# A change to a kernel

A Trainium2 kernel in raw Bass. Each change is traced through the code before it is run; then its result is given, and at the end why.

## The inputs

From the reference program:

~~~python
D_MODEL = 1024
BATCH = 1
SEQ = 1024
DEPTH = 2
DEC_BATCH = 1
DEC_SEQ = 1024
PAST_LEN = 128
N_GROUPS = 4
GROUP_W = D_MODEL // N_GROUPS
HEAD_DIM = 64
CONV_A_W = 3
MLA_HEADS = GROUP_W // HEAD_DIM
MLA_NOPE = 64
MLA_ROPE = 32
MLA_V = GROUP_W // MLA_HEADS
MLA_Q_RANK = 3 * D_MODEL // 16
MLA_KV_RANK = D_MODEL // 8
ROPE_THETA = 10000.0
CONV_C_W = 31
SWA_HEADS = GROUP_W // HEAD_DIM
SWA_KV_HEADS = 2
SWA_G = SWA_HEADS // SWA_KV_HEADS
WINDOW = 128
BLOCK = 128
N_BUCKETS = 32
MAX_DIST = 128
EPS = 1e-6
NEG = -1e30
IN_SIZES = (
    GROUP_W, GROUP_W, GROUP_W, GROUP_W,
    MLA_Q_RANK, MLA_KV_RANK, MLA_ROPE, GROUP_W,
    GROUP_W, GROUP_W, GROUP_W,
    SWA_HEADS * HEAD_DIM, SWA_KV_HEADS * HEAD_DIM,
    SWA_KV_HEADS * HEAD_DIM, GROUP_W,
)
IN_WIDTH = sum(IN_SIZES)
kernel_name = "hybrid_parallel_group_encoder"
_drawn_inputs = setup_inputs
def setup_inputs(seed: int = 0) -> dict:
    key = jax.random.key(seed)
    ks = jax.random.split(key, 20)
    f = jnp.float32
    nrm = lambda k, shape, sc: jax.random.normal(k, shape, f) * sc
    return {
        "x_prompt": jax.random.normal(ks[0], (BATCH, SEQ, D_MODEL), f),
        "x_sample": jax.random.normal(ks[1], (DEC_BATCH, DEC_SEQ, D_MODEL), f),
        "g_pre": 1.0 + nrm(ks[2], (DEPTH, D_MODEL), 0.01),
        "g_post": 1.0 + nrm(ks[3], (DEPTH, D_MODEL), 0.01),
        "w_in": nrm(ks[4], (DEPTH, D_MODEL, IN_WIDTH), D_MODEL ** -0.5),
        "w_out": nrm(ks[5], (DEPTH, N_GROUPS * GROUP_W, D_MODEL), (N_GROUPS * GROUP_W) ** -0.5),
        "conv_a_w": nrm(ks[6], (DEPTH, CONV_A_W, GROUP_W), CONV_A_W ** -0.5),
        "conv_a_b": nrm(ks[7], (DEPTH, GROUP_W), 0.01),
        "mla_g_q": 1.0 + nrm(ks[8], (DEPTH, MLA_Q_RANK), 0.01),
        "mla_w_q_up": nrm(ks[9], (DEPTH, MLA_Q_RANK, MLA_HEADS * (MLA_NOPE + MLA_ROPE)), MLA_Q_RANK ** -0.5),
        "mla_g_kv": 1.0 + nrm(ks[10], (DEPTH, MLA_KV_RANK), 0.01),
        "mla_w_kv_up": nrm(ks[11], (DEPTH, MLA_KV_RANK, MLA_HEADS * (MLA_NOPE + MLA_V)), MLA_KV_RANK ** -0.5),
        "conf_w_dw": nrm(ks[12], (DEPTH, CONV_C_W, GROUP_W), CONV_C_W ** -0.5),
        "conf_b_dw": nrm(ks[13], (DEPTH, GROUP_W), 0.01),
        "conf_ln_g": 1.0 + nrm(ks[14], (DEPTH, GROUP_W), 0.01),
        "conf_ln_b": nrm(ks[15], (DEPTH, GROUP_W), 0.01),
        "conf_w_pw": nrm(ks[16], (DEPTH, GROUP_W, GROUP_W), GROUP_W ** -0.5),
        "swa_sink": nrm(ks[17], (DEPTH, SWA_HEADS), 0.5),
        "rel_bias": nrm(ks[18], (N_BUCKETS, SWA_HEADS), 0.5),
    }
def setup_inputs(seed=0):
    import zlib
    import numpy as np
    out = dict(_drawn_inputs(seed))
    spreads = {}
    factors = {'g_post': 5.161,
     'conv_a_b': 5.527,
     'mla_g_q': 8.0,
     'mla_g_kv': 8.0,
     'conf_b_dw': 4.748,
     'conf_ln_g': 7.963,
     'conf_ln_b': 8.0,
     'swa_sink': 64.0}
    for name, (base, spread) in spreads.items():
        noise = np.random.default_rng([zlib.crc32(name.encode()), seed]).standard_normal(out[name].shape)
        drawn = base * np.exp(spread * noise) if base else spread * noise
        out[name] = __import__('jax').numpy.asarray(drawn.astype(out[name].dtype))
    for name, factor in factors.items():
        out[name] = (out[name] * factor).astype(out[name].dtype)
    return out
~~~

## The kernel

This version passes the check below. Parts that the changes do not touch are left out, as marked.

~~~python
import math
from contextlib import ExitStack
import numpy as np
import concourse.bass as bass
from concourse import mybir
F32 = mybir.dt.float32
F32R = mybir.dt.float32r
ACT = mybir.ActivationFunctionType
ALU = mybir.AluOpType
AX = mybir.AxisListType
P = 128
D = 1024
T = 1024
L = 2
S = 2
KD = D // P
NT = T // P
HALF = 512
GW = D // 4
HD = 64
HEADS = GW // HD
NOPE, ROPE = 64, 32
QR, KVR = 3 * D // 16, D // 8
TAPS_A, TAPS_C = 3, 31
PAD_C = (TAPS_C - 1) // 2
BUCKETS, WINDOW, MAX_DIST = 32, 128, 128
EPS = 1e-6
NEG = -1e30
EARLY = 4
B_SCALE = (NOPE + ROPE) ** -0.5
D_SCALE = HD ** -0.5
CHUNKS = ["dq0", "dq1", "dk", "dv", "dg0", "dg1",
# ... lines 33 to 35 left out
C = {name: n for n, name in enumerate(CHUNKS)}
NC = len(CHUNKS)
LATER = ["pw0", "pw1", "bcast_kv", "dv_t", "bv0", "bv1", "rope", "rope_sw",
# ... lines 39 to 41 left out
RAW = CHUNKS[:16] + ["w_pw"] + CHUNKS[16:] + ["w_q", "w_kv"] + [f"w_out{k}" for k in range(KD)]
POS = {name: n for n, name in enumerate(RAW)}
RAWS = 3
STATS = 3
XS = 4
XP = 2
TH = ["dg0", "dg1", "cvb0", "cvb1", "cg0", "cg1", "ag0", "ag1", "bg0", "cz0", "cz1", "bg1"]
TH = {name: n + 1 for n, name in enumerate(TH)}
CAT = {"ag0": 0, "ag1": 1, "bg0": 2, "bg1": 3, "cg0": 4, "cg1": 5, "dg0": 6, "dg1": 7}
P_AW, P_AB = 0, 2 * TAPS_A
P_CW = P_AB + 2
P_CB = P_CW + 2 * TAPS_C
P_LG, P_LB = P_CB + 2, P_CB + 4
P_GQ, P_GKV = P_CB + 6, P_CB + 8
P_SINK = P_GKV + 1
P_N = P_SINK + HEADS
NB = HEADS * NT
W_OUT_AT = {NB * 5 // 8 + 2 * k: k for k in range(EARLY)}
class Chain:
    def __init__(self, eng, sem):
        self.eng, self.sem, self.n = eng, sem, 0
    def add(self, ins):
        self.n += 1
        ins.then_inc(self.sem, 1)
        return self.n
    def wait(self, n=None):
        n = self.n if n is None else n
        if n > 0:
            self.eng.wait_ge(self.sem, n)
def build(nc, x, w_in, w_out, w_q, w_kv, w_pw, par, g_pre, g_post, rel_bias, onehot, band, rope, y):
    with ExitStack() as ctx:
        base = nc.sbuf_base
        top = [(base + 63) // 64 * 64]
        def region(kb):
            at = top[0]
            top[0] += int(kb * 1024)
            assert top[0] <= nc.sbuf_usable_end, (top[0], nc.sbuf_usable_end)
            return at
        def at(name, shape, dt, addr):
            return nc.alloc_sbuf_tensor_at(name, shape, dt, offset=addr)
        def sem(name):
            return ctx.enter_context(nc.semaphore(name))
# ... lines 84 to 94 left out
        r_pw = region(4)
# ... lines 96 to 98 left out
        K = 1024
# ... lines 100 to 105 left out
        Pd = at("Pd", [P, 2, 2, 384], F32, r_big + 40 * K)
# ... lines 107 to 127 left out
        UP = T + 2 * PAD_C + 2
# ... lines 129 to 142 left out
        small = [r_small]
        def sm(name, cols, dt=F32, rows=P):
            t = at(name, [rows, cols], dt, small[0])
            small[0] += (4 * cols + 31) // 32 * 32
            assert small[0] <= top[0]
            return t
        ident = sm("ident", P)
# ... lines 150 to 159 left out
        rsq = sm("rsq", NT)
        ngs = sm("ngs", HEADS)
        oss = sm("oss", NT)
        ors = sm("ors", NT)
        dmx = sm("dmx", 4)
        dnm = sm("dnm", 4)
        des = sm("des", 4)
        dsm = sm("dsm", 4)
        dex = sm("dex", 4)
        drc = sm("drc", 4)
        bmx = sm("bmx", NB)
        bnb = sm("bnb", NB)
        bsm = sm("bsm", NB)
        brc = sm("brc", NB)
        tmpD = at("tmpD", [P, 2, P], F32, r_pw)
        tmpB = at("tmpB", [P, 2, 256], F32, r_pw)
        rbB = at("rbB", [P, 2, 256], F32, r_pw + 2 * K)
        junk = at("junk", [P, D], F32, r_b + 8 * K)
        oh = at("oh", [BUCKETS, 512], F32, r_cat)
        rb = at("rb", [BUCKETS, HEADS], F32, r_cat + 2 * K)
        bandT = at("bandT", [HEADS, 512], F32, r_cat + 4 * K)
        bvec = at("bvec", [HEADS, 512], F32, r_cat + 6 * K)
        ps = ctx.enter_context(nc.psum_tensor("ps", [P, 8, 512], F32))
        vec_dram = nc.dram_tensor("bias_by_distance", (HEADS, P, 512), F32, kind="Internal")
        p_ld, p_st, p_rd, p_id, p_mm, p_bv = (sem(n) for n in ("p_ld", "p_st", "p_rd", "p_id", "p_mm", "p_bv"))
        with nc.Block() as block:
            @block.gpsimd
            def _(pool):
                pool.memset(ident[:, :], 0.0).then_inc(p_id, 1)
                pool.memset(ones[:, :], 1.0)
                pool.memset(expo[:, :], -0.5)
                pool.wait_ge(p_id, 1)
                pool.affine_select(out=ident[:, :], in_=ident[:, :], compare_op=ALU.not_equal, fill=1.0,
                                   base=0, pattern=[[-1, P]], channel_multiplier=1).then_inc(p_id, 1)
            @block.sync
            def _(sp):
# ... lines 196 to 199 left out
                sp.wait_ge(p_bv, 1)
                sp.dma_start(vec_dram.ap(), bvec[:, :].unsqueeze(1).broadcast_to([HEADS, P, 512])).then_inc(p_st, 16)
                sp.wait_ge(p_st, 16)
                sp.dma_start(bias[:, :, :], bass.AP(vec_dram, P - 1, [[511, P], [512 * P, HEADS], [1, 384]])
                             ).then_inc(p_rd, 16)
                for n in range(XP):
                    sp.dma_start(xp[:, n, :], x[0, n * P:(n + 1) * P, :]).then_inc(p_rd, 16)
                sp.dma_start(gpre[:, :], g_pre[0:1].broadcast_to([P, D])).then_inc(p_rd, 16)
                for i in range(RAWS):
                    sp.dma_start(raw[:, i, :], w_in[0, i]).then_inc(p_rd, 16)
# ... lines 210 to 212 left out
            def _(pe):
                pe.wait_ge(p_ld, 48)
                pe.matmul(ps[0:HEADS, 0, :], rb[:, :], oh[:, :], start=True, stop=True).then_inc(p_mm, 1)
            @block.vector
            def _(dve):
                dve.wait_ge(p_mm, 1)
                dve.tensor_tensor(bvec[:, :], ps[0:HEADS, 0, :], bandT[:, :], ALU.add).then_inc(p_bv, 1)
        names = ("next_ld gpost_ld sq_ok rs_ok xn_ok xt_ok hhi hlo whi wlo ch_done th_ok th_used "
                 "pads_ok own_dve own_act own_pool conv_own conv_ok st_cp mcol_ok xc_ok xsq_ok cvar_ok crs_ok y_ok "
                 "chi_ok clo_ok st_b bsq_ok bstat_ok brs_ok dst_hi dst_lo vd_hi vd_lo lat_hi lat_lo kr_ok "
                 "ke_hi ke_lo ko_ok zero_ok ds_mm ds_ok dm_ok de_ok dr_ok dp_ok dt_mm dpt_hi dpt_lo do_mm do_tmp do_ok "
                 "rbc_ok vb_hi vb_lo qr_ok qr_hi qr_lo kt_ok k_hi k_lo q_hi q_lo qrope_ok "
                 "bs_mm bm_ok be_ok br_ok bt_mm bpt_hi bpt_lo bo_mm bo_tmp bo_ok "
                 "chi2 clo2 o_mm osq_ok ovar_ok ors_ok o1_ok o2_ok "
                 "free0 free1").split()
        q = {n: sem(n) for n in names}
        x_ld = [sem(f"x_ld{i}") for i in range(XS)]
        y_st = [sem(f"y_st{i}") for i in range(XS)]
        w_ld = [sem(f"w_ld{i}") for i in range(RAWS)]
        per_pass = list(q.values()) + x_ld + y_st + w_ld
# ... lines 233 to 243 left out
        def x_tile(n):
            return xp[:, n, :] if n < XP else xs[:, (n - XP) % XS, :]
        def x_landed(n):
            return x_ld[(n - XP) % XS], 16 * ((n - XP) // XS + 1)
        def residual_landed(n):
            before = len([m for m in range(XP, NT) if (m - XP) % XS == n % XS])
            return x_ld[n % XS], 16 * (before + n // XS + 1)
        def free_at(name):
            s_, value = read_by[name]
            return q[s_], value
        def pair(c):
            return ps[:, 2 * (c % 2):2 * (c % 2) + 2, :].rearrange("p b n -> p (b n)")
        def chunk_ps(name):
            return pair(C[name])
        def keys(n):
            k0, k1 = max(0, n - 1), min(NT - 1, n + 1)
            return k0, k1 - k0 + 1, (k0 - n + 1) * P
        DU = [(n, kv) for n in range(NT) for kv in range(2)]
        CONV_STEPS = {C["cg0"] + i: t for i, t in enumerate(
            np.array_split(np.arange(TAPS_C), C["bq0"] - C["cg0"]))}
        with nc.Fori(0, L) as layer:
          with nc.Fori(0, S) as seq:
            with nc.Block() as block:
                @block.sync
                def _(sp):
                    lay = bass.ds(layer, 1)
                    sq_ = bass.ds(seq, 1)
                    def load_g(src, s_):
                        sp.dma_start(gvec[:, :], src[lay].broadcast_to([P, D])).then_inc(s_, 16)
                    def load_x(src, n, slot):
                        sp.dma_start(xs[:, slot, :], src[sq_, n * P:(n + 1) * P, :]
                                     .rearrange("o p d -> (o p) d")).then_inc(x_ld[slot], 16)
                    def load_norm(src):
                        for n in range(XP, NT):
                            if n >= XP + XS:
                                sp.wait_ge(q["xt_ok"], n - XS + 1)
                            load_x(src, n, (n - XP) % XS)
                    def prefetch(src, seq_, lay_):
                        for n in range(XP):
                            sp.dma_start(xp[:, n, :], src[seq_, n * P:(n + 1) * P, :].rearrange("o p d -> (o p) d")
                                         ).then_inc(q["next_ld"], 16)
                        sp.dma_start(gpre[:, :], g_pre[lay_].broadcast_to([P, D])).then_inc(q["next_ld"], 16)
                        for i in range(RAWS):
                            sp.dma_start(raw[:, i, :], w_in[lay_, i].rearrange("o p n -> (o p) n")
                                         ).then_inc(q["next_ld"], 16)
                        sp.dma_start(parT[:, :], par[lay_].rearrange("o p c -> (o p) c")).then_inc(q["next_ld"], 16)
# ... lines 290 to 313 left out
                    def residual(src):
                        for n in range(NT):
                            if n < XS:
                                sp.wait_ge(q["bs_mm"], NB)
                            else:
                                sp.wait_ge(y_st[n % XS], 16)
                            load_x(src, n, n % XS)
                            if n >= 1:
                                store(n - 1)
                    def store(n):
                        sp.wait_ge(q["o2_ok"], n + 1)
                        sp.dma_start(y[sq_, n * P:(n + 1) * P, :].rearrange("o p d -> (o p) d"),
                                     xs[:, n % XS, :]).then_inc(y_st[n % XS], 16)
# ... lines 327 to 343 left out
                def _(pe):
                    mm, tr = pe.matmul, pe.transpose
                    three = ((0, 0), (0, 1), (1, 0))
                    def x_transpose(n):
                        pe.wait_ge(q["xn_ok"], n + 1)
                        if n >= 2:
                            pe.wait_ge(q["hlo"], n - 1)
                        b = 4 + 2 * (n % 2)
                        for k in range(KD):
                            last = tr(ps[:, b + k // 4, k % 4 * P:(k % 4 + 1) * P],
                                      x_tile(n)[:, k * P:(k + 1) * P], ident[:, :])
                        last.then_inc(q["xt_ok"], 1)
                    def wait_pair(c):
                        if c >= 2:
                            pe.wait_ge(*free_at(by_number[c - 2]))
# ... lines 359 to 371 left out
                    def column_sums(bank, col, parts):
                        for n in range(NT):
                            for j, t in enumerate(parts):
                                last = mm(ps[:, bank, col + n:col + n + 1], t[:, n * P:(n + 1) * P],
                                          ones[0:t.shape[0], 0:1], start=(j == 0), stop=(j == len(parts) - 1))
                        return last
                    def spread(dst, src):
                        for n in range(NT):
                            last = tr(dst[:, n * P:(n + 1) * P], src[:, n:n + 1].broadcast_to([P, P]),
                                      ident[:, :])
                        return last
# ... lines 383 to 414 left out
                    for m in range(2):
# ... lines 416 to 425 left out
                        last.then_inc(q["ch_done"], 1)
                    pe.wait_ge(q["brs_ok"], 1)
                    wait_pair(C["bcast_kv"])
                    spread(chunk_ps("bcast_kv"), brs[:, NT:2 * NT]).then_inc(q["ch_done"], 1)
# ... lines 430 to 434 left out
                    def d_scores(u):
                        n, kv = DU[u]
                        k0, nk, _ = keys(n)
                        if u >= 2:
                            pe.wait_ge(q["ds_ok"], u - 1)
                        else:
                            pe.wait_ge(*free_at(("dv_t", "bcast_kv")[u]))
                        for g in range(2):
                            for part in range(2):
                                last = mm(ps[:, 2 * (u % 2) + g, 0:nk * P],
                                          Qst[:, 2 * kv + g, n * P:(n + 1) * P],
                                          Kst[:, kv, part, k0 * P:(k0 + nk) * P],
                                          start=(part == 0), stop=(part == 1))
                        last.then_inc(q["ds_mm"], 1)
                    def d_transpose(u):
                        n, kv = DU[u]
                        _, nk, _ = keys(n)
                        pe.wait_ge(q["dp_ok"], u + 1)
                        if u >= 1:
                            pe.wait_ge(q["dpt_lo"], u)
                        else:
                            pe.wait_ge(q["y_ok"], 2)
                        for b in range(nk):
                            for g in range(2):
                                last = tr(bank45[:, (2 * b + g) * P:(2 * b + g + 1) * P],
                                          Pd[:, u % 2, g, b * P:(b + 1) * P], ident[:, :])
                        last.then_inc(q["dt_mm"], 1)
                    def d_out(u):
                        n, kv = DU[u]
                        k0, nk, _ = keys(n)
                        pe.wait_ge(q["dpt_lo"], u + 1)
                        if u >= 2:
                            pe.wait_ge(q["do_ok"], u - 1)
                        for b in range(nk):
                            for part in range(2):
                                last = mm(ps[:, 6 + u % 2, 0:2 * P], Vd[:, k0 + b, kv, :, :],
                                          PTd[:, u % 2, part, b * 2 * P:(b + 1) * 2 * P],
                                          start=(b == 0 and part == 0), stop=(b == nk - 1 and part == 1))
                        last.then_inc(q["do_mm"], 1)
                    pe.wait_ge(q["dst_lo"], 8)
                    pe.wait_ge(q["vd_lo"], 1)
                    pe.wait_ge(q["bstat_ok"], 3)
                    NU = len(DU)
# ... lines 478 to 485 left out
                    for c, t0 in (("bv0", 0), ("bv1", NT // 2)):
                        pe.wait_ge(q["ds_ok"], NU)
                        wait_pair(C[c])
                        for i in range(NT // 2):
# ... lines 490 to 494 left out
                    def q_up(name, col):
                        c = C[name]
                        for kt, rows in ((0, P), (1, QR - P)):
                            for a, b in three:
                                for h in range(2):
                                    last = mm(ps[:, 2 * (c % 2) + h, :], wup[0:rows, a, kt, col:col + P],
                                              qlR[0:rows, kt, b, h * HALF:(h + 1) * HALF],
                                              start=(kt == 0 and (a, b) == (0, 0)),
                                              stop=(kt == 1 and (a, b) == (1, 0)))
                        last.then_inc(q["ch_done"], 1)
# ... lines 505 to 540 left out
                    def b_transpose(u):
                        pe.wait_ge(q["be_ok"], u + 1)
                        for half in range(2):
                            if u >= 1:
                                pe.wait_ge(q["bpt_lo"], 2 * u + half - 1)
                            else:
                                pe.wait_ge(q["dpt_lo"], NU)
                            for k in range(NT // 2):
                                col = half * HALF + k * P
                                last = tr(ps[:, 4 + half, k * P:(k + 1) * P], Pb[:, u % 2, col:col + P], ident[:, :])
                            last.then_inc(q["bt_mm"], 1)
# ... lines 552 to 596 left out
                def _(pool):
                    own = Chain(pool, q["own_pool"])
                    def rsqrt(dst, src, signal):
                        pool.tensor_tensor(dst, src, expo[:, 0:src.shape[1]], ALU.pow).then_inc(signal, 1)
                    for n in range(NT):
                        pool.wait_ge(q["sq_ok"], n + 1)
                        own.add(pool.tensor_scalar(ss[:, n:n + 1], ss[:, n:n + 1], 1.0 / D, EPS, ALU.mult, ALU.add))
                        own.wait()
                        rsqrt(rs[:, n:n + 1], ss[:, n:n + 1], q["rs_ok"])
                    pool.wait_ge(q["cvar_ok"], 1)
                    rsqrt(crs[:, :], cvar[:, :], q["crs_ok"])
                    pool.wait_ge(q["bstat_ok"], 3)
                    own.add(pool.tensor_tensor(brs[:, 0:NT], bvar[:, 0:NT], expo[:, :], ALU.pow))
                    rsqrt(brs[:, NT:2 * NT], bvar[:, 2 * NT:3 * NT], q["brs_ok"])
                    own.wait()
                    pool.tensor_scalar(rsq[:, :], brs[:, 0:NT], B_SCALE, None, ALU.mult).then_inc(q["brs_ok"], 1)
                    for u, (n, kv) in enumerate(DU):
                        _, nk, _ = keys(n)
                        pool.wait_ge(q["dr_ok"], u + 1)
                        pool.tensor_scalar(Pd[:, u % 2, 0, 0:nk * P], Pd[:, u % 2, 0, 0:nk * P],
                                           drc[:, 2 * (u % 2):2 * (u % 2) + 1], None, ALU.mult)
                        pool.tensor_scalar(Pd[:, u % 2, 1, 0:nk * P], Pd[:, u % 2, 1, 0:nk * P],
                                           drc[:, 2 * (u % 2) + 1:2 * (u % 2) + 2], None,
                                           ALU.mult).then_inc(q["dp_ok"], 1)
                    for n in range(NT):
                        pool.wait_ge(q["ovar_ok"], n + 1)
                        rsqrt(ors[:, n:n + 1], oss[:, n:n + 1], q["ors_ok"])
                @block.scalar
                def _(act):
                    own = Chain(act, q["own_act"])
                    bank45 = ps[:, 4:6, :].rearrange("p b n -> p (b n)")
                    def square_x(n):
                        if n >= XP:
                            act.wait_ge(*x_landed(n))
                        if n >= 1:
                            act.wait_ge(q["sq_ok"], n)
                        act.activation(junk[:, :], x_tile(n), ACT.Square,
                                       accum_out=ss[:, n:n + 1]).then_inc(q["sq_ok"], 1)
                    def h_hi(n):
                        act.wait_ge(q["xt_ok"], n + 1)
                        b = 4 + 2 * (n % 2)
                        act.activation(hT[:, 0, :, n * P:(n + 1) * P],
                                       ps[:, b:b + 2, :].rearrange("p b (k t) -> p (b k) t", t=P),
                                       ACT.Copy).then_inc(q["hhi"], 1)
                    def split_hi(name):
                        i = POS[name]
# ... lines 643 to 656 left out
                        else:
# ... lines 658 to 660 left out
                            dst = woR[int(name[5:])][:, 0, :]
                        act.activation(dst, src, ACT.Copy).then_inc(q["whi"], 1)
                    def tanh_half(name, src):
                        n = TH[name]
                        if n > 1:
                            act.wait_ge(q["th_used"], n - 1)
                        return act.activation(th[:, :], src, ACT.Tanh, scale=0.5).then_inc(q["th_ok"], 1)
# ... lines 668 to 688 left out
                    def b_square(j):
                        rows = (P, QR - P, P)[j]
                        act.wait_ge(*free_at(("bq0", "bq1", "bkv")[j]))
                        if j:
                            act.wait_ge(q["st_b"], j)
                        act.activation(aC[0:rows, :], rawB[0:rows, j, :], ACT.Square).then_inc(q["bsq_ok"], 1)
# ... lines 695 to 703 left out
                    for c, name in enumerate(CHUNKS):
# ... lines 705 to 717 left out
                        if name == "bg0":
# ... lines 719 to 721 left out
                            for j in range(2):
                                act.wait_ge(q["th_used"], TH[f"cz{j}"])
                                if j == 0:
                                    act.wait_ge(q["st_cp"], 3)
                                act.activation(cHi[:, j, :], accC[:, j, :], ACT.Copy).then_inc(q["chi_ok"], 1)
                    act.wait_ge(q["ch_done"], NC)
                    for j, rows, dst in ((0, P, qlR[:, 0, 0, :]), (1, QR - P, qlR[0:QR - P, 1, 0, :]), (2, P, kvR[:, 0, :])):
                        act.activation(dst, rawB[0:rows, j, :], ACT.Copy,
                                       scale=parT[0:rows, P_GQ + j:P_GQ + j + 1]).then_inc(q["lat_hi"], 1)
                    for h in range(HEADS):
                        r = HD * (h % 2)
                        act.activation(Qst[r:r + HD, h, :], rawD[r:r + HD, h // 2, :], ACT.Copy).then_inc(q["dst_hi"], 1)
                    for kv in range(2):
                        r = HD * kv
                        for r2 in range(0, P, HD):
                            act.activation(Kst[r2:r2 + HD, kv, 0, :], rawD[r:r + HD, 2, :], ACT.Copy).then_inc(q["dst_hi"], 1)
                    act.wait_ge(q["ch_done"], C["bcast_kv"] + 1)
                    act.activation(rbc[:, :], chunk_ps("bcast_kv"), ACT.Copy).then_inc(free_at("bcast_kv")[0], 1)
                    act.wait_ge(q["ch_done"], C["dv_t"] + 1)
                    act.activation(Vd[:, :, :, 0, :], chunk_ps("dv_t").rearrange("p (t v d) -> p t v d", t=NT, v=2),
                                   ACT.Copy).then_inc(q["vd_hi"], 1)
                    act.wait_ge(q["kr_ok"], 1)
                    act.wait_ge(q["dst_lo"], 8)
                    act.activation(Ke[HD:HD + ROPE, 0, :], rawB[HD:HD + ROPE, 1, :], ACT.Copy).then_inc(q["ke_hi"], 1)
                    act.wait_ge(q["ke_lo"], 1)
                    act.activation(Ko[ROPE:2 * ROPE, :, :], Ke[HD:HD + ROPE, :, :].bitcast(F32), ACT.Copy).then_inc(q["ko_ok"], 1)
                    act.wait_ge(q["lat_lo"], 3)
                    split_hi("w_q")
                    split_hi("w_kv")
                    def d_exp(u):
                        n, kv = DU[u]
                        _, nk, _ = keys(n)
                        s2 = 2 * (u % 2)
                        act.wait_ge(q["dm_ok"], u + 1)
                        for g in range(2):
                            act.activation(Pd[:, u % 2, g, 0:nk * P], Pd[:, u % 2, g, 0:nk * P], ACT.Exp,
                                           bias=dnm[:, s2 + g:s2 + g + 1], accum_out=dsm[:, s2 + g:s2 + g + 1])
                        act.activation(dex[:, s2:s2 + 2], des[:, s2:s2 + 2], ACT.Exp).then_inc(q["de_ok"], 1)
                    def d_hi(u):
                        n, kv = DU[u]
                        _, nk, _ = keys(n)
                        act.wait_ge(q["dt_mm"], u + 1)
                        if u >= 2:
                            act.wait_ge(q["do_mm"], u - 1)
                        act.activation(PTd[:, u % 2, 0, 0:nk * 2 * P], bank45[:, 0:nk * 2 * P], ACT.Copy).then_inc(q["dpt_hi"], 1)
                    def d_half(u):
                        act.wait_ge(q["do_mm"], u + 1)
                        if u == 0:
                            act.wait_ge(q["ch_done"], C["pw1"] + 1)
                        if u >= 2:
                            act.wait_ge(q["do_ok"], u - 1)
                        b = ps[:, 6 + u % 2, :]
                        act.activation(tmpD[0:HD, u % 2, :], b[HD:P, 0:P], ACT.Copy)
                        act.activation(tmpD[HD:P, u % 2, :], b[0:HD, P:2 * P], ACT.Copy).then_inc(q["do_tmp"], 1)
                    NU = len(DU)
                    for i in range(NU + 3):
                        if i < NU:
                            d_exp(i)
                        if 1 <= i <= NU:
                            d_hi(i - 1)
                        if 2 <= i <= NU + 1:
                            d_half(i - 2)
                    for n in range(NT):
                        name = ("bv0", "bv1")[2 * n // NT]
                        i = n % (NT // 2)
                        if i == 0:
                            act.wait_ge(q["ch_done"], C[name] + 1)
                        act.activation(Vb[:, n, :, 0, :], chunk_ps(name)[:, i * GW:(i + 1) * GW]
                                       .rearrange("p (h d) -> p h d", d=HD), ACT.Copy,
                                       scale=brs[:, NT + n:NT + n + 1]).then_inc(q["vb_hi"], 1)
                    act.wait_ge(q["qr_ok"], 1)
                    act.activation(qrR[:, 0, :], qrF[:, 0, :], ACT.Copy).then_inc(q["qr_hi"], 1)
                    def head_hi(p):
                        act.wait_ge(q["kt_ok"], p + 1)
                        act.activation(Ke[0:HD, 0, :], krt[0:HD, :], ACT.Copy).then_inc(q["k_hi"], 1)
                        act.activation(Ko[HD:P, 0, :], krt[HD:P, :], ACT.Copy).then_inc(q["k_hi"], 1)
                        name = f"bqn{p}"
                        act.wait_ge(q["ch_done"], C[name] + 1)
                        act.activation(Qe[0:HD, 0, :], chunk_ps(name)[0:HD, :], ACT.Copy).then_inc(q["q_hi"], 1)
                        act.activation(Qo[HD:P, 0, :], chunk_ps(name)[HD:P, :], ACT.Copy).then_inc(q["q_hi"], 1)
                    def b_exp(u):
                        act.wait_ge(q["bm_ok"], u + 1)
                        if u >= 2:
                            act.wait_ge(q["bt_mm"], 2 * u - 2)
                        elif u == 0:
                            act.wait_ge(q["qr_lo"], 1)
                        act.activation(Pb[:, u % 2, :], pair(u), ACT.Exp, bias=bnb[:, u:u + 1],
                                       scale=rsq[:, u % NT:u % NT + 1], accum_out=bsm[:, u:u + 1]).then_inc(q["be_ok"], 1)
                    def b_hi(u):
                        w = u // 2
                        if w >= 2:
                            act.wait_ge(q["bo_mm"], w - 1)
                        for half in range(2):
                            act.wait_ge(q["bt_mm"], 2 * u + half + 1)
                            act.activation(PTb[:, w % 2, 0, half * NT // 2:(half + 1) * NT // 2, u % 2 * P:(u % 2 + 1) * P],
                                           ps[:, 4 + half, :].rearrange("p (k t) -> p k t", t=P), ACT.Copy
                                           ).then_inc(q["bpt_hi"], 1)
                    def b_half(w):
                        h = 2 * w // NT
                        act.wait_ge(q["bo_mm"], w + 1)
                        if w >= 2:
                            act.wait_ge(q["bo_ok"], w - 1)
                        r, o = ((0, HD), (HD, 0))[h % 2]
                        b = ps[:, 6 + w % 2, :]
                        act.activation(tmpB[r:r + HD, w % 2, :], b[o:o + HD, 0:256], ACT.Copy)
                        act.activation(rbB[r:r + HD, w % 2, :], b[r:r + HD, 256:512], ACT.Copy).then_inc(q["bo_tmp"], 1)
                    def cat_hi(n):
                        if n >= 2:
                            act.wait_ge(q["o_mm"], n - 1)
                        act.activation(catR[:, n % 2, 0, :, :], cat[:, :, n * P:(n + 1) * P], ACT.Copy).then_inc(q["chi2"], 1)
                    head_hi(0)
                    for i in range(NB + 4):
# ... lines 834 to 859 left out
                def _(dve):
# ... lines 861 to 864 left out
                    def minus(dst, a, hi):
                        return tt(dst, a, hi.bitcast(F32), ALU.subtract)
                    def norm_x(n):
                        dve.wait_ge(q["rs_ok"], n + 1)
                        stt(x_tile(n), x_tile(n), rs[:, n:n + 1], gpre[:, :],
                            ALU.mult, ALU.mult).then_inc(q["xn_ok"], 1)
                    def h_lo(n):
                        dve.wait_ge(q["hhi"], n + 1)
                        b = 4 + 2 * (n % 2)
                        minus(hT[:, 1, :, n * P:(n + 1) * P],
                              ps[:, b:b + 2, :].rearrange("p b (k t) -> p (b k) t", t=P),
                              hT[:, 0, :, n * P:(n + 1) * P]).then_inc(q["hlo"], 1)
# ... lines 877 to 892 left out
                    def gate(name):
                        dve.wait_ge(q["th_ok"], TH[name])
                        stt(cat[:, CAT[name], :], th[:, :], 1.0, chunk_ps(name), ALU.add, ALU.mult
                            ).then_inc(q["th_used"], 1)
# ... lines 897 to 927 left out
                    def conv_taps(taps):
                        for t in taps:
                            for j in range(2):
                                w = parT[:, P_CW + TAPS_C * j + int(t):P_CW + TAPS_C * j + int(t) + 1]
                                if t == 0:
                                    conv.add(ts(accC[:, j, :], uC[:, j, 0:T], w, None, ALU.mult))
                                else:
                                    conv.wait(conv.n - 1)
                                    conv.add(stt(accC[:, j, :], uC[:, j, int(t):int(t) + T], w, accC[:, j, :],
                                                 ALU.mult, ALU.add))
# ... lines 938 to 1015 left out
                    own.add(tt(rawB[k_r, 1, :], rawB[k_r, 1, :], ropeT[k_r, 0, :], ALU.mult))
                    own.wait()
                    tt(rawB[k_r, 1, :], rawB[k_r, 1, :], krt[k_r, :], ALU.add).then_inc(q["kr_ok"], 1)
                    for h in range(HEADS):
                        r = HD * (h % 2)
# ... lines 1021 to 1023 left out
                    for kv in range(2):
                        r = HD * kv
                        for r2 in range(0, P, HD):
                            minus(Kst[r2:r2 + HD, kv, 1, :], rawD[r:r + HD, 2, :], Kst[r:r + HD, kv, 0, :]).then_inc(q["dst_lo"], 1)
                    dve.wait_ge(q["vd_hi"], 1)
                    minus(Vd[:, :, :, 1, :], chunk_ps("dv_t").rearrange("p (t v d) -> p t v d", t=NT, v=2),
                          Vd[:, :, :, 0, :]).then_inc(q["vd_lo"], 1)
                    dve.wait_ge(q["ke_hi"], 1)
                    minus(Ke[k_r, 1, :], rawB[k_r, 1, :], Ke[k_r, 0, :]).then_inc(q["ke_lo"], 1)
                    dve.memset(Ko[0:ROPE, :, :].bitcast(F32), 0.0).then_inc(q["zero_ok"], 1)
                    dve.memset(Qo[0:ROPE, :, :].bitcast(F32), 0.0).then_inc(q["zero_ok"], 1)
                    split_lo("w_q")
                    split_lo("w_kv")
                    def d_max(u):
                        n, kv = DU[u]
                        k0, nk, b0 = keys(n)
                        s2 = 2 * (u % 2)
                        dve.wait_ge(q["ds_mm"], u + 1)
                        if u >= 2:
                            dve.wait_ge(q["dt_mm"], u - 1)
                        stt(Pd[:, u % 2, :, 0:nk * P], ps[:, s2:s2 + 2, 0:nk * P], D_SCALE,
                            bias[:, 2 * kv:2 * kv + 2, b0:b0 + nk * P], ALU.mult, ALU.add).then_inc(q["ds_ok"], 1)
                        dve.wait_ge(q["ds_ok"], u + 1)
                        own.add(dve.tensor_reduce(dmx[:, s2:s2 + 2], Pd[:, u % 2, :, 0:nk * P], AX.X, ALU.max))
                        own.wait()
                        own.add(stt(dnm[:, s2:s2 + 2], dmx[:, s2:s2 + 2], -1.0, ngs[:, 2 * kv:2 * kv + 2], ALU.mult, ALU.min))
                        own.wait()
                        tt(des[:, s2:s2 + 2], dnm[:, s2:s2 + 2], parT[:, P_SINK + 2 * kv:P_SINK + 2 * kv + 2],
                           ALU.add).then_inc(q["dm_ok"], 1)
                    def d_recip(u):
                        s2 = 2 * (u % 2)
                        dve.wait_ge(q["de_ok"], u + 1)
                        own.add(tt(dsm[:, s2:s2 + 2], dsm[:, s2:s2 + 2], dex[:, s2:s2 + 2], ALU.add))
                        own.wait()
                        dve.reciprocal(drc[:, s2:s2 + 2], dsm[:, s2:s2 + 2]).then_inc(q["dr_ok"], 1)
                    def d_lo(u):
                        n, kv = DU[u]
                        _, nk, _ = keys(n)
                        dve.wait_ge(q["dpt_hi"], u + 1)
                        minus(PTd[:, u % 2, 1, 0:nk * 2 * P], bank45[:, 0:nk * 2 * P],
                              PTd[:, u % 2, 0, 0:nk * 2 * P]).then_inc(q["dpt_lo"], 1)
                    def d_combine(u):
                        n, kv = DU[u]
                        dve.wait_ge(q["do_tmp"], u + 1)
                        b, t = ps[:, 6 + u % 2, :], tmpD[:, u % 2, :]
                        own.add(tt(t[0:HD, :], b[0:HD, 0:P], t[0:HD, :], ALU.add))
                        own.add(tt(t[HD:P, :], b[HD:P, P:2 * P], t[HD:P, :], ALU.add))
                        own.wait()
                        y_ = cat[:, 6 + kv, n * P:(n + 1) * P]
                        stt(y_, t, 0.5, y_, ALU.mult, ALU.mult).then_inc(q["do_ok"], 1)
                    NU = len(DU)
                    for i in range(NU + 3):
                        if i < NU:
                            d_max(i)
                        if 1 <= i <= NU:
                            d_lo_u = i - 1
                        if i < NU:
                            d_recip(i)
                        if 1 <= i <= NU:
                            d_lo(d_lo_u)
                        if 2 <= i <= NU + 1:
                            d_combine(i - 2)
                    for n in range(NT):
                        name = ("bv0", "bv1")[2 * n // NT]
                        i = n % (NT // 2)
                        dve.wait_ge(q["vb_hi"], (n | 1) + 1)
                        stt(Vb[:, n, :, 1, :], chunk_ps(name)[:, i * GW:(i + 1) * GW].rearrange("p (h d) -> p h d", d=HD),
                                brs[:, NT + n:NT + n + 1], Vb[:, n, :, 0, :].bitcast(F32), ALU.mult, ALU.subtract
                                ).then_inc(q["vb_lo"], 1)
                    dve.wait_ge(q["ch_done"], C["rope"] + 1)
                    tt(qrF[:, 0, :], chunk_ps("rope"), ropeT[:, 0, :], ALU.mult).then_inc(free_at("rope")[0], 1)
                    dve.wait_ge(q["ch_done"], C["rope_sw"] + 1)
                    tt(qrF[:, 1, :], chunk_ps("rope_sw"), ropeT[:, 1, :], ALU.mult).then_inc(free_at("rope_sw")[0], 1)
                    dve.wait_ge(*free_at("rope"))
                    dve.wait_ge(*free_at("rope_sw"))
                    tt(qrF[:, 0, :], qrF[:, 0, :], qrF[:, 1, :], ALU.add).then_inc(q["qr_ok"], 1)
                    dve.wait_ge(q["qr_hi"], 1)
                    minus(qrR[:, 1, :], qrF[:, 0, :], qrR[:, 0, :]).then_inc(q["qr_lo"], 1)
                    dve.wait_ge(q["qr_lo"], 1)
                    def head_lo(p):
# ... lines 1104 to 1107 left out
                        else:
                            own.wait()
                            dve.wait_ge(q["kr_ok"], 1)
                            dve.wait_ge(*free_at("bcast_kv"))
                        tt(krt[:, :], chunk_ps(name), rbc[:, :], ALU.mult).then_inc(q["kt_ok"], 1)
                        for j, h in enumerate((2 * p, 2 * p + 1)):
                            Q, r = ((Qe, HD), (Qo, ROPE))[j]
# ... lines 1115 to 1122 left out
                    def b_max(u):
                        dve.wait_ge(q["bs_mm"], u + 1)
                        own.add(dve.tensor_reduce(bmx[:, u:u + 1], pair(u), AX.X, ALU.max))
                        own.wait()
                        ts(bnb[:, u:u + 1], bmx[:, u:u + 1], rsq[:, u % NT:u % NT + 1], -1.0,
                           ALU.mult, ALU.mult).then_inc(q["bm_ok"], 1)
                    def b_lo(u):
                        w = u // 2
                        for half in range(2):
                            dve.wait_ge(q["bpt_hi"], 2 * u + half + 1)
                            dst = PTb[:, w % 2, :, half * NT // 2:(half + 1) * NT // 2, u % 2 * P:(u % 2 + 1) * P]
                            minus(dst[:, 1], ps[:, 4 + half, :].rearrange("p (k t) -> p k t", t=P), dst[:, 0]
                                  ).then_inc(q["bpt_lo"], 1)
                    def b_recip(u):
                        dve.wait_ge(q["be_ok"], u + 1)
                        dve.reciprocal(brc[:, u:u + 1], bsm[:, u:u + 1]).then_inc(q["br_ok"], 1)
                    def b_combine(w):
                        h, i = divmod(2 * w, NT)
                        dve.wait_ge(q["bo_tmp"], w + 1)
                        r = HD * (h % 2)
                        rows = slice(r, r + HD)
                        b, t = ps[:, 6 + w % 2, :], tmpB[rows, w % 2, :]
                        own.add(tt(t, b[rows, 0:256], t, ALU.add))
                        own.wait()
                        own.add(tt(t, t, rbB[rows, w % 2, :], ALU.mult))
                        own.wait()
                        y_ = cat[rows, 2 + h // 2, i * P:(i + 2) * P]
                        stt(y_, t, 0.5, y_, ALU.mult, ALU.mult).then_inc(q["bo_ok"], 1)
                    def cat_lo(n):
                        dve.wait_ge(q["chi2"], n + 1)
                        minus(catR[:, n % 2, 1, :, :], cat[:, :, n * P:(n + 1) * P], catR[:, n % 2, 0, :, :]).then_inc(q["clo2"], 1)
# ... lines 1154 to 1186 left out
def _buckets(rel):
    half = BUCKETS // 2
    exact = half // 2
    n = np.abs(rel)
    large = exact + (np.log(np.maximum(n, 1) / exact) / math.log(MAX_DIST / exact) * (half - exact)).astype(np.int32)
    large = np.minimum(large, half - 1)
    return (rel > 0).astype(np.int32) * half + np.where(n < exact, n, large).astype(np.int32)
def _constants():
    dist = np.arange(512) - 255
    onehot = (np.arange(BUCKETS)[:, None] == _buckets(dist)[None, :]).astype(np.float32)
    band = np.broadcast_to(np.where(np.abs(dist) <= WINDOW, 0.0, NEG).astype(np.float32), (HEADS, 512))
    inv = np.float32(10000.0) ** (-np.arange(0, ROPE, 2, dtype=np.float32) / np.float32(ROPE))
    ang = np.arange(T, dtype=np.float32)[None, :] * inv[:, None]
    cos, sin = np.cos(ang), np.sin(ang)
    rope = np.stack([np.tile(np.concatenate([cos, cos]), (4, 1)), np.tile(np.concatenate([-sin, sin]), (4, 1))])
    return onehot, np.ascontiguousarray(band), rope.astype(np.float32)
# ... lines 1203 to 1215 left out
def _q_columns():
    h = np.arange(HEADS)[:, None] * (NOPE + ROPE)
    rot = NOPE + np.arange(ROPE)
    return np.concatenate([(h + np.arange(NOPE)).ravel(), (h + rot).ravel(), (h + np.roll(rot, -(ROPE // 2))).ravel()])
def _kv_columns():
    h = np.arange(HEADS)[:, None] * 2 * HD
    return np.concatenate([(h + np.arange(HD)).ravel(), (h + HD + np.arange(HD)).ravel()])
def kernel(x_prompt, x_sample, g_pre, g_post, w_in, w_out, conv_a_w, conv_a_b, mla_g_q, mla_w_q_up,
# ... lines 1224 to 1230 left out
    def blocks(a):
        return a.reshape(L, -1, 2, P).transpose(0, 3, 2, 1).reshape(L, P, -1)
# ... lines 1233 to 1254 left out
    ins = [nc.dram_tensor(n, a.shape, mybir.dt.from_np(a.dtype), kind="ExternalInput").ap() for n, a in arrays.items()]
    y = nc.dram_tensor("y", (S, T, D), F32, kind="ExternalOutput").ap()
# ... lines 1257 to 1260 left out
~~~

## The check

Each version is built for the chip and then run in the instruction-level simulator with its race detector on. The run must end, and the outputs must be finite and agree with the reference within bounds. A version can fail by a data race, a semaphore race, a deadlock, NaN or inf, wrong values, a read of memory that it has not written, or a refusal by the build. The simulator fills memory that was never written with NaN and refuses most reads of bytes that still belong to an earlier tile. The race detector takes semaphore waits and drains, with what follows from them, as order. Queue order serves between TensorE's matmuls and transposes, except in the row-tile case below; on another engine it does not order a compute instruction's write after an earlier compute instruction's read, whatever the distance. It also counts as data races, when nothing orders them, two engines on one PSUM bank and 32-partition quadrant, reads included; two matmuls from different row tiles of one tiling mode into one bank and quadrant; and two Pool instructions in which different Q7 cores both read or both write the same 16 partitions, the cores being counted from each operand's start partition. A wait on an engine's compute instruction covers its earlier compute instructions. Most reads of SBUF or PSUM bytes last written under another tensor's name are refused, padding included.

## Change 1, to the kernel above

~~~diff
--- before.py
+++ after.py
@@ -166,12 +166,13 @@
         des = sm("des", 4)
         dsm = sm("dsm", 4)
         dex = sm("dex", 4)
-        drc = sm("drc", 4)
+        drc = sm("drc", 4 * NT)
         bmx = sm("bmx", NB)
         bnb = sm("bnb", NB)
         bsm = sm("bsm", NB)
         brc = sm("brc", NB)
         tmpD = at("tmpD", [P, 2, P], F32, r_pw)
+        rbD = at("rbD", [P, 2, P], F32, r_pw + K)
         tmpB = at("tmpB", [P, 2, 256], F32, r_pw)
         rbB = at("rbB", [P, 2, 256], F32, r_pw + 2 * K)
         junk = at("junk", [P, D], F32, r_b + 8 * K)
@@ -220,7 +221,7 @@
         names = ("next_ld gpost_ld sq_ok rs_ok xn_ok xt_ok hhi hlo whi wlo ch_done th_ok th_used "
                  "pads_ok own_dve own_act own_pool conv_own conv_ok st_cp mcol_ok xc_ok xsq_ok cvar_ok crs_ok y_ok "
                  "chi_ok clo_ok st_b bsq_ok bstat_ok brs_ok dst_hi dst_lo vd_hi vd_lo lat_hi lat_lo kr_ok "
-                 "ke_hi ke_lo ko_ok zero_ok ds_mm ds_ok dm_ok de_ok dr_ok dp_ok dt_mm dpt_hi dpt_lo do_mm do_tmp do_ok "
+                 "ke_hi ke_lo ko_ok zero_ok ds_mm ds_ok dm_ok de_ok dr_ok dt_mm dpt_hi dpt_lo do_mm do_tmp do_ok "
                  "rbc_ok vb_hi vb_lo qr_ok qr_hi qr_lo kt_ok k_hi k_lo q_hi q_lo qrope_ok "
                  "bs_mm bm_ok be_ok br_ok bt_mm bpt_hi bpt_lo bo_mm bo_tmp bo_ok "
                  "chi2 clo2 o_mm osq_ok ovar_ok ors_ok o1_ok o2_ok "
@@ -449,7 +450,7 @@
                     def d_transpose(u):
                         n, kv = DU[u]
                         _, nk, _ = keys(n)
-                        pe.wait_ge(q["dp_ok"], u + 1)
+                        pe.wait_ge(q["de_ok"], u + 1)
                         if u >= 1:
                             pe.wait_ge(q["dpt_lo"], u)
                         else:
@@ -462,9 +463,13 @@
                     def d_out(u):
                         n, kv = DU[u]
                         k0, nk, _ = keys(n)
-                        pe.wait_ge(q["dpt_lo"], u + 1)
                         if u >= 2:
                             pe.wait_ge(q["do_ok"], u - 1)
+                        pe.wait_ge(q["dr_ok"], u + 1)
+                        for g in range(2):
+                            tr(ps[:, 6 + u % 2, (2 + g) * P:(3 + g) * P],
+                               drc[:, 2 * u + g:2 * u + g + 1].broadcast_to([P, P]), ident[:, :])
+                        pe.wait_ge(q["dpt_lo"], u + 1)
                         for b in range(nk):
                             for part in range(2):
                                 last = mm(ps[:, 6 + u % 2, 0:2 * P], Vd[:, k0 + b, kv, :, :],
@@ -610,14 +615,6 @@
                     rsqrt(brs[:, NT:2 * NT], bvar[:, 2 * NT:3 * NT], q["brs_ok"])
                     own.wait()
                     pool.tensor_scalar(rsq[:, :], brs[:, 0:NT], B_SCALE, None, ALU.mult).then_inc(q["brs_ok"], 1)
-                    for u, (n, kv) in enumerate(DU):
-                        _, nk, _ = keys(n)
-                        pool.wait_ge(q["dr_ok"], u + 1)
-                        pool.tensor_scalar(Pd[:, u % 2, 0, 0:nk * P], Pd[:, u % 2, 0, 0:nk * P],
-                                           drc[:, 2 * (u % 2):2 * (u % 2) + 1], None, ALU.mult)
-                        pool.tensor_scalar(Pd[:, u % 2, 1, 0:nk * P], Pd[:, u % 2, 1, 0:nk * P],
-                                           drc[:, 2 * (u % 2) + 1:2 * (u % 2) + 2], None,
-                                           ALU.mult).then_inc(q["dp_ok"], 1)
                     for n in range(NT):
                         pool.wait_ge(q["ovar_ok"], n + 1)
                         rsqrt(ors[:, n:n + 1], oss[:, n:n + 1], q["ors_ok"])
@@ -772,13 +769,15 @@
                             act.wait_ge(q["do_ok"], u - 1)
                         b = ps[:, 6 + u % 2, :]
                         act.activation(tmpD[0:HD, u % 2, :], b[HD:P, 0:P], ACT.Copy)
-                        act.activation(tmpD[HD:P, u % 2, :], b[0:HD, P:2 * P], ACT.Copy).then_inc(q["do_tmp"], 1)
+                        act.activation(tmpD[HD:P, u % 2, :], b[0:HD, P:2 * P], ACT.Copy)
+                        act.activation(rbD[0:HD, u % 2, :], b[0:HD, 2 * P:3 * P], ACT.Copy)
+                        act.activation(rbD[HD:P, u % 2, :], b[HD:P, 3 * P:4 * P], ACT.Copy).then_inc(q["do_tmp"], 1)
                     NU = len(DU)
                     for i in range(NU + 3):
+                        if 1 <= i <= NU:
+                            d_hi(i - 1)
                         if i < NU:
                             d_exp(i)
-                        if 1 <= i <= NU:
-                            d_hi(i - 1)
                         if 2 <= i <= NU + 1:
                             d_half(i - 2)
                     for n in range(NT):
@@ -1055,7 +1054,7 @@
                         dve.wait_ge(q["de_ok"], u + 1)
                         own.add(tt(dsm[:, s2:s2 + 2], dsm[:, s2:s2 + 2], dex[:, s2:s2 + 2], ALU.add))
                         own.wait()
-                        dve.reciprocal(drc[:, s2:s2 + 2], dsm[:, s2:s2 + 2]).then_inc(q["dr_ok"], 1)
+                        dve.reciprocal(drc[:, 2 * u:2 * u + 2], dsm[:, s2:s2 + 2]).then_inc(q["dr_ok"], 1)
                     def d_lo(u):
                         n, kv = DU[u]
                         _, nk, _ = keys(n)
@@ -1069,6 +1068,8 @@
                         own.add(tt(t[0:HD, :], b[0:HD, 0:P], t[0:HD, :], ALU.add))
                         own.add(tt(t[HD:P, :], b[HD:P, P:2 * P], t[HD:P, :], ALU.add))
                         own.wait()
+                        own.add(tt(t, t, rbD[:, u % 2, :], ALU.mult))
+                        own.wait()
                         y_ = cat[:, 6 + kv, n * P:(n + 1) * P]
                         stt(y_, t, 0.5, y_, ALU.mult, ALU.mult).then_inc(q["do_ok"], 1)
                     NU = len(DU)
@@ -1076,11 +1077,8 @@
                         if i < NU:
                             d_max(i)
                         if 1 <= i <= NU:
-                            d_lo_u = i - 1
-                        if i < NU:
-                            d_recip(i)
-                        if 1 <= i <= NU:
-                            d_lo(d_lo_u)
+                            d_recip(i - 1)
+                            d_lo(i - 1)
                         if 2 <= i <= NU + 1:
                             d_combine(i - 2)
                     for n in range(NT):
~~~

### Trace

1. The diff, in order.
 - `drc` grows from 4 to `4 * NT` = 32 columns.
 - `rbD` [P, 2, P] is new at `r_pw + K`.
 - Semaphore `dp_ok` goes.
 - `d_transpose` waits on `de_ok` instead of `dp_ok`.
 - `d_out` gains a `dr_ok` wait and two transposes into bank 6 + u%2, columns 256 to 511. The `dpt_lo` wait moves after them.
 - The Pool loop scaling Pd goes.
 - `d_half` gains two copies into `rbD`, and `do_tmp` moves to the last.
 - ACT runs `d_hi(i-1)` before `d_exp(i)`.
 - `reciprocal` writes `drc[:, 2u:2u+2]`.
 - `d_combine` gains a multiply by `rbD`.
 - DVE runs `d_recip(i-1)` in place of `d_recip(i)`.

2. `drc`: DU has 16 units, so u=15 writes columns 30:32 of 32, in bounds. Its storage goes from 32 to 128 bytes. The small region's total is left out and the growth is 96 bytes, so no sum is formed.

3. `rbD`: `tmpD` is 2*128*4 = 1024 bytes at r_pw, so `rbD` holds bytes 1024 to 2047 of the 4 KiB region, clear of `rbB` at 2048. It overlaps `tmpB` slot 1 and the pointwise weights. Could it overwrite weights still in use? The copies follow `act.wait_ge(q["ch_done"], C["pw1"] + 1)` at u=0, after the pw matmuls. Could `tmpB` overwrite `rbD` before `d_combine(15)`? `b_half(0)` waits `bo_mm` 1. The lines of `b_out` are left out, but `b_transpose(1)` waits `bpt_lo`, and `b_lo` sits on DVE behind all D combines. `b_half` also follows `b_hi`, which waits `bt_mm`. `b_hi(1)` needs a transpose gated by `bpt_lo` 1, and window 0 contains unit 1. That orders the reuse.

4. `dp_ok`: the printed increments and the printed wait vanish together. Is Pd ready for the transpose? `d_exp(u)` runs two Exps and then the `dex` Exp with `de_ok`; waiting for u+1 covers the earlier instructions of ACT. Pd is now unnormalised and nothing else changes it. `d_max(u)` still waits `dt_mm` u-1, so the transpose of u-2 has read the slot.

5. New PE transposes, u=0. Input is `drc[:, 0:1].broadcast_to([P, P])`, fp32 with fp32 identity, the form `spread` uses; output is fp32 PSUM. `dr_ok` 1 comes from `reciprocal(0)`, so the column is written. Are earlier readers of bank 6 finished now that `dpt_lo` comes later? `dr_ok` 1 covers all DVE work before it, and `d_recip(0)` waited `de_ok` 1, which covers ACT through `d_exp(0)`. Compared with `dpt_lo` 1, only `d_hi(0)` and `d_lo(0)` fall out, and they read bank 4. For u=2, `do_ok` 1 precedes the transposes; `d_combine(0)` waited `do_tmp` 1, so both readers of bank 6 are done. u=15 waits `do_ok` 14, the combine of 13 in bank 7.

6. Does the following `start=True` matmul destroy columns 256 to 511? The Trainium skill's PSUM page says such a matmul clears the bank's written bits but not the data. The transposes precede the group, so they cannot clear bits in its middle either. Output columns 0:256 accumulate over nk*2 matmuls as before, and the reciprocals stay readable.

7. Values: `in[p, j] = drc[p]` gives `out[j, p] = drc[p]`, a reciprocal per query along the free dimension on all partitions. Rows 0:64 of `t` are g=0, from columns 0:P; `rbD[0:HD]` takes 2P:3P, g=0. Rows 64:128 take P:2P and 3P:4P, both g=1. The product with V is linear, so scaling afterwards is equivalent. `dnm` is the minimum of -max and `ngs`; the probabilities stay at or below about 1 and the denominator includes the sink term.

8. `d_half` and `d_combine`: all four copies end in `do_tmp`, whose wait covers the three before it. The `rbD` slot is rewritten at u>=2 after `do_ok` u-1. On DVE, both adds are waited, the multiply is added to `own` and waited, then `stt` reads `t`. Both halves of the slot are written under `rbD` before the read. Offsets are partitions 0 and 64 with matching spans; ACT and DVE may read PSUM.

9. The small two-slot buffers under the later `d_recip`. `dsm` is the risky one: ACT `d_exp(2)` writes `dsm[:, 0:2]`; has `reciprocal(0)` read it? DVE issues max0; max1, recip0, lo0; max2. `d_exp(2)` waits `dm_ok` 3 from max2, which lies behind recip0 on DVE, so that wait covers it, and the `dex` read likewise. Next, `d_max(2)` writes `dnm` and `des`, read by `d_exp(0)`: recip0 waited `de_ok` 1 before max2. DVE's own reads of `dnm` by `tt` fall under `dm_ok` 1, then `de_ok` 1. `dmx` has own waits. At u=15, max15 follows recip13, the same distance of two. `drc` columns are not reused within the pass.

10. Could the swapped order hang? The PE loop of D units is left out (478 to 485). ACT iteration i needs `dt_mm` i for `d_hi(i-1)`: transpose(i-1) needs `de_ok` i, from ACT iteration i-1, and `dpt_lo` i-1, from `d_lo(i-2)` in DVE iteration i-1, whose `dpt_hi` i-1 comes from ACT iteration i-1. Neither needs `d_exp(i)`. If d_out(i-2) precedes it on PE, it needs `dr_ok` i-1, also DVE iteration i-1. If scores(i+1) precede it, they need `ds_ok` i, from max(i-1). `d_out(u)` needing `dr_ok` u+1 asks for DVE iteration u+1 after max(u+1); its `dpt_lo` wait already asked for that same iteration, so no new demand on the PE order appears.
 First trip: DVE max0; ACT exp0; DVE max1, recip0; PE transpose0; ACT hi0; DVE lo0.
 Last: i=16 gives recip15, lo15, combine14 against hi15, half14; i=17 ends with half15 and combine15. All counts reach 16.

11. PSUM neighbours: `d_max` reads banks 0 to 3, `d_hi` then `d_lo` read 4 and 5 in `dpt_hi` order, and `d_half` then `d_combine` read 6 or 7 in `do_tmp` order. The early transposes of u touch only the bank released by u-2. No two engines meet.

12. Weighing: no fault was found. The riskiest new access is the transpose into bank 6 + u%2 ahead of `dpt_lo`, closed by `do_ok` u-1 and, at the start, by `dr_ok`; next is the rewrite of `dsm`, closed by `dm_ok` behind `d_recip(u-2)`. The left-out PE loop and small-region total leave some doubt. The forecast is a pass.

Verdict before the run: it passes the check (chance of passing: 88 in 100).

### Result

The version failed with a data race.

~~~text
RaceCondition: Single-core race (core 0)
READ(rsq_108) without proper synchronization with prior op WRITE(rsq_108) which is Pool instruction #30, but this READ is only synchronized with Pool instructions through #29.
Prior Instruction I-3997 :  PL TensorScalarPtr wait:S[own_pool]>=9 out=[dt.float32@rsq_108_set:[[8, 128], [1, 8]]] in=[dt.float32@brs_107_set:[[16, 128], [1, 8]], 0.10206207261596575] op0=AluOpType.mult reverse0=False op1=AluOpType.bypass reverse1=False apply_transpose=False is_tensor_scalar_addr=False is_scalar_tensor_tensor=False is_tensor_tensor_scan=False negate_second_output=False  update:S[brs_ok]++1
Current Instruction I-5557 : DVE TensorScalarPtr wait:S[own_dve]>=114 out=[dt.float32@bnb_119_set:[[32, 128], [1, 1]]] in=[dt.float32@bmx_118_set:[[32, 128], [1, 1]], dt.float32@rsq_108_set:[[8, 128], [1, 1]], -1] op0=AluOpType.mult reverse0=False op1=AluOpType.mult reverse1=False apply_transpose=False is_tensor_scalar_addr=False is_scalar_tensor_tensor=False is_tensor_tensor_scan=False negate_second_output=False  update:S[bm_ok]++1
~~~

## Trying a fix

The message says DVE I-5557, the `ts` of `b_max` writing `bnb`, reads `rsq` while ordered only after Pool #29; Pool #30, I-3997, writes `rsq` and raises `brs_ok` to 2. PE waits only for `brs_ok` 1, which is #29, the rsqrt of `brs[:, NT:2 * NT]`. Before the change, the Pool scaling of Pd followed #30, and its `dp_ok` reached PE at `d_transpose`, then ACT and DVE. Removing that loop and replacing the wait with `de_ok` cut this only path. A repair must put #30 before both readers, `b_max` and `b_exp`. A wait for `brs_ok` 2 in `b_max(0)` does so: `b_exp` waits for `bm_ok`, raised behind it. A wait in `b_exp` alone would come too late for DVE. No other printed line reads `rsq`.

~~~diff
--- before.py
+++ after.py
@@ -1120,4 +1120,6 @@
                             minus(Q[rows, 1, :], chunk_ps(name)[rows, :], Q[rows, 0, :]).then_inc(q["q_lo"], 1)
                     def b_max(u):
+                        if u == 0:
+                            dve.wait_ge(q["brs_ok"], 2)
                         dve.wait_ge(q["bs_mm"], u + 1)
                         own.add(dve.tensor_reduce(bmx[:, u:u + 1], pair(u), AX.X, ALU.max))
~~~

`brs_ok` gets exactly two increments per pass, so reaching 2 proves that Pool #30 has finished; DVE then holds that order for every later `b_max`, and ACT gains it through `bm_ok`. No hang should follow, since Pool needs only `bstat_ok` 3 and its own chain for that write. No space or count changes. The remaining risk is a second lost order or a fault in the reused `r_pw` bytes, hidden until now; the D phase has already run past the detector once. Chance of passing: 91 in 100.

The patched version passed the check.

The pass confirms that a DVE wait for `brs_ok` 2 before `b_max(0)` closes the race and that nothing else fails the check; the patched version was not run on a chip. It cures the fault and gives up no part of change 1. "Pool needs only `bstat_ok` 3 and its own chain" is false: its queue first passes the `sq_ok` and `cvar_ok` waits. Raising PE's `brs_ok` wait to 2 is another place, untested.

## Why change 1 failed

The rule is the check's: a wait on an engine's compute instruction covers its earlier compute instructions, never a later one. The deleted `dp_ok` wait had protected the `rsq` readers only because it stood for a later Pool instruction.

On a chip the engines run independently, so the order is really missing. Yet DVE reads `rsq` only after all 16 D units, while Pool writes it right after `brs`. A stale read looks unlikely; not run.

The trace in hindsight. Step 4 went wrong: "the printed increments and the printed wait vanish together. Is Pd ready for the transpose?" It tested only the data that `dp_ok` was named for, although the wait also published every earlier Pool instruction to the PE.

The printed code showed the loss. The instruction just before the deleted loop writes `rsq`, and `b_max` and `b_exp` read it with no printed wait between that covers the write. No step listed Pool's remaining outputs and their readers.

Step 12's "no fault was found" rests on that gap. The `drc` growth of 96 bytes, the `rbD` offsets and the semaphore counts of steps 9 and 10 hold, and the patched version keeps those parts of change 1.

To carry over. When a change deletes a wait on an engine's semaphore, list that engine's earlier reads and writes, and those of other engines that it had itself waited for, and find, for each later access that conflicts with one, another chain of order that covers it; here `brs_ok` reached 2 but was awaited only at 1.
